# A change to a kernel

A Trainium2 kernel in raw Bass. Each change is traced through the code before it is run; then its result is given, and at the end why.

## The inputs

From the reference program:

~~~python
D_MODEL = 1024
BATCH = 1
SEQ = 256
DEPTH = 2
SB_HEADS = 8
SB_HEAD_DIM = D_MODEL // SB_HEADS
SB_WIDTH = SB_HEADS * SB_HEAD_DIM
SB_BLOCK = 128
S5_WIDTH = D_MODEL // 2
S5_GROUP = 16
S5_GROUPS = S5_WIDTH // S5_GROUP
S5_STATE = 64
S5_DT_MIN = 1e-3
S5_DT_MAX = 1e-1
EVEN_IN = 4 * SB_WIDTH + 2 * S5_WIDTH
EVEN_MIX = SB_WIDTH + S5_WIDTH
GLA_HEADS = 4
GLA_KEY = D_MODEL // 2
GLA_VAL = D_MODEL
GLA_DK = GLA_KEY // GLA_HEADS
GLA_DV = GLA_VAL // GLA_HEADS
GLA_RANK = 16
GLA_TAU = 16.0
GLA_CHUNK = 64
ODD_IN = 2 * GLA_KEY + 2 * GLA_VAL + GLA_RANK
N_EVEN = (DEPTH + 1) // 2
N_ODD = DEPTH // 2
EPS = 1e-6
ATT_PATTERNS = ((128, 1), (512, 4), (2048, 16))
N_ATT_GROUPS = 3
ATT_HEADS_PER_GROUP = 4
ATT_HEAD_DIM = 128
ATT_QKV = N_ATT_GROUPS * ATT_HEADS_PER_GROUP * ATT_HEAD_DIM
ATT_OUT = ATT_HEADS_PER_GROUP * ATT_HEAD_DIM
ATT_BLOCK = 128
RET_HEADS = 4
RET_QK_DIM = D_MODEL // RET_HEADS
RET_V_DIM = D_MODEL // RET_HEADS
RET_QK = RET_HEADS * RET_QK_DIM
def setup_inputs(seed=0):
    out = dict(first_inputs(seed))
    for name, value in second_inputs(seed + 1).items():
        if name != "x":
            out[name + "_2"] = value
    return out
def setup_inputs(seed=0):
    import zlib
    import numpy as np
    out = dict(_drawn_inputs(seed))
    spreads = {}
    factors = {'even_norm_g': 3.888,
     'sb_q_norm_g': 8.0,
     'sb_k_norm_g': 8.0,
     's5_lambda_re': 64.0,
     's5_lambda_im': 38.144,
     's5_log_dt': 39.336,
     's5_b_re': 54.432,
     's5_b_im': 55.984,
     's5_c_re': 54.288,
     's5_c_im': 53.336,
     's5_b_glu': 8.0,
     'odd_norm_g': 2.777,
     'gla_b_gate': 2.793,
     'gla_o_norm_g': 5.865,
     'norm_w_2': 8.0,
     'b_ada_2': 8.0,
     'ret_gn_w_2': 8.0,
     'final_norm_w_2': 32.703}
    for name, (base, spread) in spreads.items():
        noise = np.random.default_rng([zlib.crc32(name.encode()), seed]).standard_normal(out[name].shape)
        drawn = base * np.exp(spread * noise) if base else spread * noise
        out[name] = __import__('jax').numpy.asarray(drawn.astype(out[name].dtype))
    for name, factor in factors.items():
        out[name] = (out[name] * factor).astype(out[name].dtype)
    return out
~~~

## The kernel

This version passes the check below. Parts that the changes do not touch are left out, as marked.

~~~python
import math
from contextlib import ExitStack
import numpy as np
import concourse.bass as bass
from concourse import mybir
F32 = mybir.dt.float32
F32R = mybir.dt.float32r
I32 = mybir.dt.int32
ALU = mybir.AluOpType
ACT = mybir.ActivationFunctionType
AX = mybir.AxisListType.X
P = 128
KP = 2
NRAW, NHL = 5, 3
AHEAD = 2
# ... lines 16 to 38 left out
    def of(self, *key):
        return self.sem, self.value[key]
# ... lines 41 to 43 left out
    def wait_ge(self, sem, value):
        if self.seen.get(sem.name, 0) < value:
            self.seen[sem.name] = value
            self.eng.wait_ge(sem, value)
# ... lines 48 to 51 left out
    def mark(self, events, *key):
        events.count += 1
        assert events.value[key] == events.count, (events.sem.name, key, events.value[key], events.count)
        self.prev = (events.sem, events.count)
        return events.sem, 1
# ... lines 57 to 100 left out
UNSCALED = (1,)
def program(nc, t, out):
    ctx = ExitStack()
    with ctx:
# ... lines 105 to 108 left out
        def events(name, keys):
            return Events(sem(name), keys)
        X = sb("X", [P, 2, 1024])
        HTh, HTl = sb("HTh", [P, 8, 256], F32R), sb("HTl", [P, 8, 256], F32R)
# ... lines 113 to 117 left out
        TK = sb("TK", [P, 2, 2, 512])
        CI = sb("CI", [P, 256])
# ... lines 120 to 126 left out
        IDENT, ONES = CI[:, 0:128], CI[:, 128:256]
        HN = TK[:, :, :, :].rearrange("p a b c -> p a (b c)")
# ... lines 129 to 138 left out
            def take(self, *dims):
                n = int(np.prod(dims))
                a = AR[:, self.at:self.at + n]
                self.at += n
                assert self.at <= ARW, self.at
                if len(dims) == 2:
                    a = a.rearrange("p (a b) -> p a b", a=dims[0])
                elif len(dims) == 3:
                    a = a.rearrange("p (a b c) -> p a b c", a=dims[0], b=dims[1])
                return a
# ... lines 149 to 156 left out
        co, at = {}, 0
# ... lines 158 to 162 left out
        QT, KT = A0.take(8, 256), A0.take(8, 256)
# ... lines 164 to 175 left out
        TC, TS = A0.take(16, 64), A0.take(16, 64)
# ... lines 177 to 200 left out
        Acols, Bcols = [cols(8) for _ in range(2)], [cols(8) for _ in range(2)]
# ... lines 202 to 226 left out
        HN32 = flat(OR).rearrange("p (a b) -> p a b", a=8)
# ... lines 228 to 248 left out
        def group(name, kind, w, c0, n, ks, lhs, into, first=True, final=True):
# ... lines 250 to 268 left out
        for name, c0 in L0_ORDER:
# ... lines 270 to 277 left out
        for name, c0, n in L1_ORDER:
# ... lines 279 to 287 left out
        H0 = [len(pieces), len(pieces) + 108]
# ... lines 289 to 304 left out
        NP = len(pieces)
# ... lines 306 to 330 left out
        HI, LO = events("hi", range(NP)), events("lo", range(NP))
# ... lines 332 to 336 left out
        before = {n: ring[i - NHL] for i, n in enumerate(ring) if i >= NHL}
# ... lines 338 to 341 left out
        def w_in(n):
            w = KP * pieces[n]["n"]
            return (RAW[:, n % NRAW, 0:w],) + tuple(x[:, 0:w] for x in parts(n))
        made = {2 * n - 1: [n + AHEAD] for n in range(1, NP - AHEAD)}
# ... lines 346 to 352 stand in the diff
            return s_raw[n % NRAW], 16 * (n // NRAW + 1)
        l_x = [sem(f"l_x{i}") for i in range(2)]
        (l_cols, l_ci, l_cr, l_pos, l_br, l_tri, l_sbm, l_gm, l_res, l_wg, l_atm, l_dec, l_g0, l_g1,
         l_fw, l_cb, l_u4) = (sem(n) for n in ("l_cols l_ci l_cr l_pos l_br l_tri l_sbm l_gm l_res l_wg l_atm l_dec "
# ... lines 357 to 363 left out
        done, bank_of = {}, {}
        def side(*name):
            return side_done, done[name]
        L2, H4 = range(2), range(4)
        ROWS = events("rows", [1])
        SUMSQ = events("sumsq", [(0, 0), (0, 1)] + [(l, ti, n) for l in range(1, 5) for ti in L2 for n in L2])
        RSTD = events("rstd", [(l, ti) for l in range(5) for ti in L2 if (l, ti) != (1, 0)])
        HN_V = events("hn_v", [(l, ti) for l in (0, 2, 3) for ti in L2])
        HN_P, HN_A = events("hn_p", [(0, ti) for ti in L2]), events("hn_a", [(l, ti) for l in (2, 3) for ti in L2])
        TURNS = ([(0, ti, 2 * q + r) for q in L2 for ti in L2 for r in L2]
# ... lines 374 to 381 stand in the diff
        GA = events("gemm_act", [(n, ti) for n in ("u", "v0", "v1", "gv0", "gv1") for ti in L2]
                    + [(n, l, i, ti) for l in L2 for n, i, _ in H_ORDER if n in ("qa", "ka", "va", "vr")
                       for ti in L2])
# ... lines 385 to 390 left out
        turned = ([("sb", 0, 0), ("sb", 0, 2), ("sb", 1, 0), ("sb", 1, 2), ("glu", 0), ("glu", 2)]
# ... lines 392 to 394 left out
        YT_HI, YT_LO = events("yt_hi", turned), events("yt_lo", turned)
# ... lines 396 to 400 left out
        SB_Z = events("sb_z", [(b, h) for b in L2 for h in H4])
        SB_LN = events("sb_ln", [(b, i) for b in L2 for i in L2])
        SB_SP = events("sb_sp", [(b, i) for b in L2 for i in L2])
        SB_W = events("sb_w", [(b, h) for b in L2 for h in H4])
# ... lines 405 to 414 left out
        S5_M2 = events("s5_m2", [(q, r) for q in H4 for r in L2])
        S5_IN = events("s5_in", [(x, q) for q in H4 for x in ("a1", "a2", "c1", "c2")])
        S5_G = events("s5_g", L2)
        S5_H = events("s5_h", H4)
        S5_Y = events("s5_y", H4)
        GELU_A = events("gelu_a", [("sq", 0), ("sq", 1), ("th", 0), ("th", 1), ("hi", 0), ("hi", 1)])
        GELU_V = events("gelu_v", [("u", 0), ("u", 1), ("y", 0), ("y", 1), ("lo", 0), ("lo", 1)])
# ... lines 422 to 426 left out
        MOD = events("mod", [(0, "c"), (0, 4), (1, "c"), (0, 5), (1, 4), (1, 5)])
# ... lines 428 to 457 left out
        def tensor_program():
# ... lines 459 to 461 left out
            def take(name, freed_by, hold=False):
                count[0] += 1
                while count[0] % 4 in held:
                    count[0] += 1
                b = count[0] % 4
                if b in free:
                    pe.wait_ge(*free[b])
                free[b] = freed_by
                if hold:
                    held.add(b)
                bank_of[name] = B[b]
                return B[b]
            def told(*name):
                count[1] += 1
                done[name] = count[1]
                return side_done, 1
# ... lines 478 to 530 left out
            def split_half(n, ti):
# ... lines 532 to 542 left out
                for c in range(KP):
# ... lines 544 to 548 left out
                    else:
                        pe.wait_ge(*HT_LO.of(layer_of(p["group"]), ti, k // 2))
# ... lines 551 to 584 left out
            for n in groups:
                if n in ("o0a", "o0b", "o0d"):
                    ready[n] = lambda k: [YT_LO.of("sb", k // 4, k % 4 // 2 * 2)]
                elif n == "glu":
                    ready[n] = lambda k: [GELU_V.of("lo", k // 2)]
# ... lines 590 to 597 left out
                elif n[0] == "o2":
                    ready[n] = lambda k, l=n[1]: [YT_LO.of("mrg", l, k // 2 * 2)]
                elif n[0] == "close":
                    ready[n] = lambda k, l=n[1] - 2: [YT_LO.of("mrg", l, k // 2 * 2)]
# ... lines 602 to 608 stand in the diff
                else:
                    pe.wait_ge(*((HN_A if l else HN_P) if q else HN_V).of(l, ti))
                for j in range(4):
                    c = 512 * q + 128 * j
                    ins = nc.tensor.transpose(ps[:, 128 * j:128 * j + 128], (X if l in UNSCALED else HN)[:, ti, c:c + 128],
# ... lines 614 to 627 stand in the diff
                if part == 0:
                    ps = take(("near",), S5_NEAR.of("k"), hold=True)
                    pe.wait_ge(*S5_P.of("dd"))
                    nc.tensor.matmul(ps[:, :], IDENT[0:32, :], DD.rearrange("p a b -> p (a b)"), start=True, stop=False,
                                     skip_group_check=True)
                    pe.wait_ge(*S5_BLOCK.of("him"))
                ps = bank_of["near",]
# ... lines 635 to 638 left out
                if part == 3:
                    ins.then_inc(*told("near"))
            def s5_turn(q):
                if q == 1:
                    held.clear()
                for r in range(2):
                    ps = take(("m2", q, r), S5_M2.of(q, r))
                    for j in range(4):
                        ins = nc.tensor.transpose(ps[:, 128 * j:128 * j + 128], H[r][:, 4 * q + j, :], IDENT)
                    ins.then_inc(*told("m2", q, r))
            def s5_in(q):
# ... lines 650 to 657 left out
                ins.then_inc(*told("s5in", q))
            def s5_out(q):
# ... lines 660 to 667 left out
                ins.then_inc(*told("s5y", q))
# ... lines 669 to 691 left out
            def sb_values(b):
# ... lines 693 to 695 left out
                for h in range(4):
# ... lines 697 to 699 left out
                    if h == 3:
                        ins.then_inc(*told("sbo", b, 0))
                    nc.tensor.matmul(ps[1][:, c], Z[:, h, 128:256], v[:, 0, :], start=True, stop=False)
                    ins = nc.tensor.matmul(ps[1][:, c], Z[:, h, 256:384], v[:, 1, :], start=False, stop=True)
                    if h == 3:
                        ins.then_inc(*told("sbo", b, 1))
# ... lines 706 to 718 left out
            def gla_rank():
# ... lines 720 to 723 left out
                ins.then_inc(*told("rt"))
            def gla_gate():
                for h2 in range(2):
# ... lines 727 to 733 left out
                    ins.then_inc(*told("la", h2))
            def gla_keys(ti):
# ... lines 736 to 739 left out
                ins.then_inc(*told("kd", ti))
            def gla_scores(ti):
# ... lines 742 to 747 left out
                ins.then_inc(*told("gs", ti))
            def gla_states(c):
                ti, pr = c // 2, slice(64 * (c % 2), 64 * (c % 2) + 64)
                for h2 in range(2):
# ... lines 752 to 758 left out
                    ins.then_inc(*told("gst", c, h2))
            def gla_values(ti, h2):
# ... lines 761 to 773 left out
                ins.then_inc(*told("go", ti, h2))
# ... lines 775 to 779 left out
            def att_scores(l, h):
# ... lines 781 to 788 left out
                ins.then_inc(*told("as", l, h))
            def att_turn(l, h):
                pe.wait_ge(*ATT_P.of(l, h, 1))
                for i in range(3):
# ... lines 793 to 796 left out
                    ins.then_inc(*told("ap", l, h, i))
            def att_values(l, h):
# ... lines 799 to 811 left out
                ins.then_inc(*told("ao", l, h))
# ... lines 813 to 817 left out
            def ret_scores(l, h):
# ... lines 819 to 826 left out
                ins.then_inc(*told("rs", l, h))
            def ret_values(l, h):
# ... lines 829 to 834 left out
                nc.tensor.matmul(ps[:, 256:512], ATD[:, 256:384], v[:, 1, :], start=False, stop=True).then_inc(
                    *told("ro", l, h))
            def ret_turn(l, c):
                ps = take(("yt", "ret", l, c), YT_LO.of("ret", l, c))
                pe.wait_ge(*RET_G.of(l, 1))
                turn_into(ps, lambda ti, j: OR[:, ti, 128 * (c + j):128 * (c + j) + 128]).then_inc(
                    *told("yt", "ret", l, c))
            def mrg_turn(l, c):
                ps = take(("yt", "mrg", l, c), YT_LO.of("mrg", l, c))
                pe.wait_ge(*MRG.of(l, c // 4, 1))
                turn_into(ps, lambda ti, j: M[:, ti, 128 * (c + j):128 * (c + j) + 128]).then_inc(
                    *told("yt", "mrg", l, c))
            for q in range(2):
                for ti in range(2):
                    norm_turn(0, ti, q)
            for time in range(2 * groups["zr"]["at"]):
# ... lines 851 to 853 left out
                if time in AT_TURN1:
                    norm_turn(1, *AT_TURN1[time])
# ... lines 856 to 870 left out
                    sb_values(AT_SB_VALUES.index(time))
                for b, c in AT_SB_TURN.get(time, ()):
                    sb_turn(b, c)
                if time == AT_GLU + 3:
# ... lines 875 to 880 stand in the diff
                if time == AT_GLA["gate"]:
                    gla_gate()
                if time in AT_GLA["keys"]:
                    gla_keys(AT_GLA["keys"].index(time))
# ... lines 885 to 889 left out
                    gla_values(*divmod(AT_GLA["values"].index(time), 2))
                if time in AT_GLA["turn"]:
                    gla_turn(AT_GLA["turn"][time])
# ... lines 893 to 898 stand in the diff
                    if time in AT_ATT["scores"]:
                        att_scores(l, AT_ATT["scores"].index(time))
                    if time in AT_ATT["turn"]:
# ... lines 902 to 917 left out
        def scalar_program():
            def copy(out_, ps, **kw):
                return nc.scalar.activation(out_, ps, ACT.Copy, **kw)
            def hi(n):
                raw, wh, _ = w_in(n)
                act.wait_ge(*raw_landed(n))
                if n in before:
                    act.wait_ge(*read(before[n]))
                copy(wh, raw).then_inc(*act.mark(HI, n))
            def yt_hi(c, *name):
                act.wait_ge(*S5_H.of(3))
                act.wait_ge(*side("yt", *name))
                copy(YTh[:, c:c + 2, :], pair(bank_of[("yt",) + name])).then_inc(*act.mark(YT_HI, *name))
            def yt_hi_scaled(dst, c, scale, *name):
                act.wait_ge(*side("yt", *name))
                ps = pair(bank_of[("yt",) + name])
                copy(dst[:, c, :], ps[:, 0, :], scale=scale(0))
                copy(dst[:, c + 1, :], ps[:, 1, :], scale=scale(1)).then_inc(*act.mark(YT_HI, *name))
            def scaled(l, ti):
                act.wait_ge(*RSTD.of(l, ti))
                copy(HN[:, ti, 512:1024], X[:, ti, 512:1024], scale=NR[l][:, ti:ti + 1]).then_inc(
                    *act.mark(HN_A, l, ti))
# ... lines 940 to 965 stand in the diff
                elif n == 1:
                    act.wait_ge(*RES_V.of(l, ti, "x", 1))
                else:
                    act.wait_ge(*RES_P.of(l, ti))
                i = 2 * n + ti
                nc.scalar.activation(TK[:, ti, n, :], X[:, ti, 512 * n:512 * n + 512], ACT.Square,
# ... lines 972 to 977 stand in the diff
                    turned(l, 0, 1)
                    square(l - 1, 0, 1)
                    hi(n0)
                    hi(n0 + 1)
                    turned(l, 1, 0)
                    turned(l, 1, 1)
                    turned(l, 0, 2)
                    turned(l, 0, 3)
                    turned(l, 1, 2)
                    turned(l, 1, 3)
# ... lines 988 to 1007 stand in the diff
                act.wait_ge(*tile(name, ti))
                events_ = TH2 if isinstance(name, tuple) else TH
                nc.scalar.activation(dst, ps, ACT.Tanh, scale=scale).then_inc(
                    *act.mark(events_, *((name if isinstance(name, tuple) else (name,)) + (ti,))))
            def bank_out(dst, ps, name, ti, **kw):
                act.wait_ge(*tile(name, ti))
                copy(dst, ps, **kw).then_inc(*act.mark(GA, *((name if isinstance(name, tuple) else (name,)) + (ti,))))
            def head_sums(name):
# ... lines 1016 to 1019 left out
                for ti in range(2):
                    act.wait_ge(*tile(name, ti))
                    for h in range(4):
                        c, k = slice(128 * h, 128 * h + 128), 8 * (i % 2) + 4 * ti + h
# ... lines 1024 to 1027 left out
                for ti in range(2):
                    act.wait_ge(*squared[ti])
                    copy(TK[:, i % 2, ti, :], gbank(name, ti)[:, :]).then_inc(*act.mark(HEAD_SQ, name, ti))
            def evac0(name):
# ... lines 1032 to 1034 left out
                for ti in range(2):
# ... lines 1036 to 1046 left out
                    elif name == "glu":
                        act.wait_ge(*tile(name, ti))
                        act.wait_ge(*GB_V.of("b"))
                        for k in range(2):
                            i = 2 * ti + k
                            ins = nc.scalar.activation(GY[:, i, :], bank_of["glu", ti][:, 256 * k:256 * k + 256], ACT.Tanh,
                                                       scale=0.5, bias=gbh[:, i:i + 1])
                        ins.then_inc(*act.mark(GLU_A, ti))
            def sb_log(b, time):
# ... lines 1056 to 1066 left out
                elif step < 4:
                    act.wait_ge(*sb_step[i])
                    nc.scalar.activation(s4[:, half[i]], s4[:, half[i]], ACT.Exp, scale=-1.0).then_inc(*act.tick())
                    sb_step[i] = act.prev
                else:
                    act.wait_ge(*sb_step[i])
                    nc.scalar.activation(s4[:, half[i]], s4[:, half[i]], ACT.Ln, bias=1.0).then_inc(
# ... lines 1074 to 1108 left out
            def s5_turned(q):
                act.wait_ge(*S5_BLOCK.of("im"))
                for r in range(2):
                    act.wait_ge(*side("m2", q, r))
                    copy(flat(M2[q][:, r, :, :]), bank_of["m2", q, r][:, :]).then_inc(*act.mark(S5_M2, q, r))
# ... lines 1114 to 1120 left out
            def gelu(time):
                y = flat(UT)
                for i in range(2):
# ... lines 1124 to 1127 left out
                    if time == AT_GELU["tanh"]:
                        act.wait_ge(*GELU_V.of("u", i))
                        nc.scalar.activation(S2[:, c], S2[:, c], ACT.Tanh, scale=math.sqrt(2 / math.pi)).then_inc(
                            *act.mark(GELU_A, "th", i))
                    if time == AT_GELU["hi"]:
                        act.wait_ge(*GELU_V.of("y", i))
                        copy(YTh[:, 8 + 2 * i:10 + 2 * i, :], UT[:, 2 * i:2 * i + 2, :]).then_inc(
                            *act.mark(GELU_A, "hi", i))
            def gla_log(step):
# ... lines 1137 to 1147 left out
                elif step == 2:
                    act.wait_ge(*act.prev)
                    nc.scalar.activation(flat(EG), flat(EG), ACT.Exp, scale=-1.0).then_inc(*act.tick())
                else:
                    act.wait_ge(*act.prev)
                    nc.scalar.activation(flat(EG), flat(EG), ACT.Ln, bias=1.0).then_inc(*act.mark(GLA_LA, "ln"))
            def gla_decays():
                act.wait_ge(*GLA_SC.of("g"))
                nc.scalar.activation(flat(EG), flat(EI), ACT.Exp, scale=1 / 16).then_inc(*act.mark(GLA_E, 1))
                act.wait_ge(*GLA_SC.of("d"))
                nc.scalar.activation(flat(ED), flat(ED), ACT.Exp, scale=1 / 16).then_inc(*act.mark(GLA_E, 2))
                nc.scalar.activation(flat(EI), flat(EI), ACT.Exp, scale=-1 / 16).then_inc(*act.mark(GLA_E, 3))
            def gla_values(ti, h2):
# ... lines 1161 to 1169 left out
                copy(O1[:, ti, 512 * h2:512 * h2 + 512], ps[:, :], scale=NR[1][:, ti:ti + 1]).then_inc(*act.mark(GLA_O, ti, h2))
                act.prev = junk
            def evac1(name):
                for ti in range(2):
                    ps = gbank(name, ti)
                    if name == "zr":
                        act.wait_ge(*tile(name, ti))
                        act.wait_ge(*ROWS.of(1))
                        copy(R16[:, ti, :], ps[:, 320:336], scale=NR[1][:, ti:ti + 1]).then_inc(*act.mark(GLA_R, ti))
# ... lines 1179 to 1185 left out
            def evac2(name):
                kind, l, i = name
                for ti in range(2):
# ... lines 1189 to 1202 left out
                    else:
# ... lines 1204 to 1210 left out
                        nc.scalar.activation(T12[:, ti, :], ps[:, :], ACT.Tanh, scale=0.5).then_inc(
# ... lines 1212 to 1218 left out
            def att_turned(l, h):
                for i in range(3):
                    act.wait_ge(*side("ap", l, h, i))
                    copy(PT[:, 384 * i:384 * i + 384], bank_of["ap", l, h, i][:, 0:384]).then_inc(
# ... lines 1223 to 1236 left out
            nc.scalar.activation(dt, co["log_dt"], ACT.Exp).then_inc(*act.mark(S5_A, "dt"))
            act.wait_ge(*S5_V.of("er"))
            nc.scalar.activation(er, er, ACT.Exp).then_inc(*act.mark(S5_A, "er"))
            for time in range(2 * groups["zr"]["at"] - 6):
                if time in ENDS:
                    evac0(ENDS[time])
                if time == 1:
                    act.wait_ge(*S5_V.of("angle"))
                    nc.scalar.activation(tmp, th, ACT.Sin, scale=0.5).then_inc(*act.mark(S5_A, "half"))
                    nc.scalar.activation(sn, th, ACT.Sin).then_inc(*act.mark(S5_A, "sin"))
                if time in AT_SB_EXP:
# ... lines 1248 to 1250 left out
                    nc.scalar.activation(z, z, ACT.Exp, scale=-1.0).then_inc(*act.mark(SB_EXP, b, i))
                if time in AT_HEAD_TURN:
                    key, c = AT_HEAD_TURN[time]
                    act.wait_ge(*side("ht", key, c))
                    dst, scale = (QT, gqs) if key[0] == "q" else (KT, co["sb_k_g"])
# ... lines 1256 to 1258 left out
                    copy(dst[:, k:k + 2, :], pair(bank_of["ht", key, c]), scale=scale).then_inc(
                        *act.mark(HEAD_T, key, c))
                for b in range(2):
                    if 0 <= time - AT_SB_LN[b] < 6:
                        sb_log(b, time)
                    if time == AT_SB_VALUES[b]:
                        for ti in range(2):
                            act.wait_ge(*side("sbo", b, ti))
                            copy(YB[b][:, ti, :], bank_of["sbo", b, ti][:, :]).then_inc(*act.mark(SB_O, b, ti))
                if time == AT_SB_VALUES[1]:
                    nc.scalar.activation(cact, co["c"], ACT.Tanh, scale=0.5).then_inc(*act.mark(CACT, "th"))
                if time == AT_CB:
                    act.wait_ge(*side("sbo", 1, 1))
                    act.wait_ge(l_cb, 16)
                    nc.scalar.activation(DOT0[:, 1, :], CB[:, :], ACT.Tanh, scale=0.5).then_inc(*act.mark(CACT, "row"))
# ... lines 1274 to 1285 left out
                if time in AT_GLU_OUT:
# ... lines 1287 to 1289 left out
                    copy(YTh[:, 8 + 2 * i:10 + 2 * i, :], GY[:, 2 * i:2 * i + 2, :]).then_inc(
# ... lines 1291 to 1294 left out
            for time in range(2 * groups["zr"]["at"], 2 * H0[0] - 6):
# ... lines 1296 to 1300 left out
                if time == AT_GLA["rank"]:
                    act.wait_ge(*side("rt"))
                    copy(RT[0:16, :], bank_of["rt",][0:16, 0:256]).then_inc(*act.mark(GLA_RT, "rt"))
# ... lines 1304 to 1307 left out
                if time in AT_GLA["keys"]:
                    ti = AT_GLA["keys"].index(time)
                    act.wait_ge(*side("kd", ti))
                    copy(KD[:, ti, :], bank_of["kd", ti][:, :]).then_inc(*act.mark(GLA_KD, ti))
# ... lines 1312 to 1323 left out
            for l in range(2):
                next_layer(2 + l)
                act.wait_ge(*GNH_V.of(l))
                for step in range(210):
# ... lines 1328 to 1330 left out
                    if l == 0 and step == AT_ANGLE["sin"]:
                        act.wait_ge(*ROT_V.of("angle"))
                        nc.scalar.activation(OR[:, 0, 256:512], OR[:, 0, 0:256], ACT.Sin, scale=0.5).then_inc(
# ... lines 1334 to 1339 left out
                    if step in AT_ATT["values"]:
                        h = AT_ATT["values"].index(step)
                        act.wait_ge(*side("ao", l, h))
                        copy(ATTB[:, :, 128 * h:128 * h + 128],
                             bank_of["ao", l, h][:, 0:256].rearrange("p (a b) -> p a b", a=2)).then_inc(
# ... lines 1345 to 1348 left out
                    if step in AT_RET["values"]:
# ... lines 1350 to 1352 left out
                        copy(OR[:, :, 256 * h:256 * h + 256], pair(bank_of["ro", l, h])).then_inc(
# ... lines 1354 to 1359 left out
                    for n in made.get(time, ()):
                        if n in held and step > 10:
                            act.wait_ge(*side("rs", l, 3))
# ... lines 1363 to 1366 left out
            def finish(ti, n):
# ... lines 1368 to 1370 left out
                copy(xs, xs, scale=NR[4][:, ti:ti + 1]).then_inc(*act.mark(FIN_A, ti, n))
# ... lines 1372 to 1380 left out
        def vector_program():
            vt, ts, stt = nc.vector.tensor_tensor, nc.vector.tensor_scalar, nc.vector.scalar_tensor_tensor
            def lo(n):
                raw, wh, wl = w_in(n)
                dve.wait_ge(*HI.of(n))
                vt(wl, raw, wh.bitcast(F32), ALU.subtract).then_inc(*dve.mark(LO, n))
# ... lines 1387 to 1397 left out
            def rstd8(y, ss, inv):
                v, i, h, z = (x[:, 0:y.shape[1]] for x in (rs_v, rs_i, rs_h, rs_z))
                ts(v, ss, inv, EPS, ALU.mult, ALU.add).then_inc(*dve.tick())
                dve.wait_ge(*dve.prev)
                ts(i.bitcast(I32), v.bitcast(I32), 1, None, ALU.logical_shift_right).then_inc(*dve.tick())
                first = dve.prev
                ts(h, v, -0.5, 0.0, ALU.mult, ALU.add).then_inc(*dve.tick())
                dve.wait_ge(*first)
                ts(y.bitcast(I32), i.bitcast(I32), -1.0, MAGIC, ALU.mult, ALU.add).then_inc(*dve.tick())
# ... lines 1407 to 1413 left out
            def rstd(l, ti):
                both = isinstance(ti, slice)
                k = ti if both else slice(ti, ti + 1)
# ... lines 1417 to 1419 left out
                if l == 0:
                    dve.wait_ge(*SUMSQ.of(0, ti))
                    ts(h, NSS[0][:, k], -0.5 * inv, -0.5 * EPS, ALU.mult, ALU.add).then_inc(*dve.tick())
                elif both:
# ... lines 1424 to 1426 left out
                    ts(h, e, -0.5 * inv, -0.5 * EPS, ALU.mult, ALU.add).then_inc(*dve.tick())
                else:
                    dve.wait_ge(*SUMSQ.of(l, ti, 0))
                    ts(e, NSS[l][:, k], -0.5 * inv, -0.5 * EPS, ALU.mult, ALU.add).then_inc(*dve.tick())
                    dve.wait_ge(*dve.prev)
                    dve.wait_ge(*SUMSQ.of(l, ti, 1))
                    ts(h, NSS[l][:, 2 + ti:3 + ti], -0.5 * inv, e, ALU.mult, ALU.add).then_inc(*dve.tick())
                dve.wait_ge(*dve.prev)
                ts(y.bitcast(I32), h.bitcast(I32), -0.5, MAGIC_H, ALU.mult, ALU.add).then_inc(*dve.tick())
# ... lines 1436 to 1446 left out
            def rows(l):
                dve.wait_ge(*RSTD.of(l, 1))
                if l == 1:
                    vt(R2, NR[1], NR[1], ALU.mult)
                ts(HR[l], NR[l], 0.5, None, ALU.mult).then_inc(*dve.mark(ROWS, l))
            def scaled(l, ti):
                dve.wait_ge(*RSTD.of(l, ti))
                ts(HN[:, ti, 0:512], X[:, ti, 0:512], NR[l][:, ti:ti + 1], None, ALU.mult).then_inc(
                    *dve.mark(HN_V, l, ti))
# ... lines 1456 to 1464 stand in the diff
                rows = slice(128 * ti, 128 * ti + 128)
                dve.wait_ge(*HT_HI.of(l, ti, r | 1 if l < 2 else r))
                if l < 2:
                    a, ps = co[("even_g", "odd_g")[l]], bank_of["nt", l, ti, r // 2]
                    for k in (2 * r, 2 * r + 1):
                        j = k % 4
                        ins = stt(HTl[:, k, rows], ps[:, 128 * j:128 * j + 128], a[:, k:k + 1],
                                  HTh[:, k, rows].bitcast(F32), ALU.mult, ALU.subtract)
                else:
                    c = slice(2 * r, 2 * r + 2)
                    ins = vt(HTl[:, c, rows], HN32[:, c, rows], HTh[:, c, rows].bitcast(F32), ALU.subtract)
                ins.then_inc(*dve.mark(HT_LO, l, ti, r))
# ... lines 1477 to 1482 stand in the diff
                    turned(l, 0, 1)
                    residual(l - 1, 1, 0)
                    lo(n0)
                    lo(n0 + 1)
                    residual(l - 1, 1, 1)
                    turned(l, 1, 0)
                    turned(l, 1, 1)
                    turned(l, 0, 2)
                    turned(l, 0, 3)
                    turned(l, 1, 2)
# ... lines 1493 to 1518 stand in the diff
                key = (name if two else (name,)) + (ti,)
                dve.wait_ge(*(TH2 if two else TH).of(*key))
                stt(dst, dst, 1.0, ps, ALU.add, ALU.mult).then_inc(*dve.mark(SILU2 if two else SILU, *key))
            def sincos(x, tmp, angle, part=None):
                if part in (None, 0):
                    ts(tmp, x, 1.0 / (2 * math.pi), RND, ALU.mult, ALU.add).then_inc(*dve.tick())
                    dve.wait_ge(*dve.prev)
                    ts(tmp, tmp, -RND, 0.0, ALU.add, ALU.add).then_inc(*dve.tick())
# ... lines 1527 to 1532 left out
                if part in (None, 2):
                    dve.wait_ge(*turns[0])
                    ts(x, x, 3.1415925, -3.1415925, ALU.min, ALU.max).then_inc(*dve.mark(angle, "angle"))
            turns = [None]
            def angle_step(i):
# ... lines 1538 to 1542 left out
                elif i == 1:
                    dve.wait_ge(*turns[0])
                    ts(x, tmp, co["theta"], None, ALU.mult).then_inc(*dve.tick())
# ... lines 1546 to 1549 left out
            def cos_of(c, tmp, half, ends, key):
# ... lines 1551 to 1553 left out
                ts(c, c, -2.0, 1.0, ALU.mult, ALU.add).then_inc(*dve.mark(ends, key))
# ... lines 1555 to 1602 left out
            def s5_factor():
                lr, li, ni = co["lam_re"], co["lam_im"], LP[:, 1, 0, :]
                dve.wait_ge(*S5_V.of("lp"))
                ts(nr, LP[:, 0, 0, :], -1.0, None, ALU.add).then_inc(*dve.tick())
# ... lines 1607 to 1673 left out
            def s5_table(v):
                m = 1 << v
                cb, sb_ = (PW[:, v + 1, k, :].unsqueeze(2).to_broadcast([P, 16, m]) for k in range(2))
                c0, s0 = TC[:, :, 0:m], TS[:, :, 0:m]
# ... lines 1678 to 1686 left out
                vt(x1, c0, cb, ALU.mult).then_inc(*dve.tick())
# ... lines 1688 to 1690 left out
                vt(y2, c0, sb_, ALU.mult).then_inc(*dve.tick())
# ... lines 1692 to 1716 left out
            def gelu(time):
                y = flat(UT)
                for i in range(2):
                    c = slice(512 * i, 512 * i + 512)
                    if time == AT_GELU["cube"]:
                        dve.wait_ge(*GELU_A.of("sq", i))
                        ts(S2[:, c], S2[:, c], 0.044715, 1.0, ALU.mult, ALU.add).then_inc(*dve.tick())
                        dve.wait_ge(*dve.prev)
                        vt(S2[:, c], S2[:, c], y[:, c], ALU.mult).then_inc(*dve.mark(GELU_V, "u", i))
                    if time == AT_GELU["y"]:
# ... lines 1727 to 1729 left out
                        ts(y[:, c], S2[:, c], 0.5, None, ALU.mult).then_inc(*dve.mark(GELU_V, "y", i))
                    if time == AT_GELU["lo"]:
                        k = slice(8 + 2 * i, 10 + 2 * i)
                        dve.wait_ge(*GELU_A.of("hi", i))
# ... lines 1734 to 1750 left out
            def sb_weights(b, h):
                dve.wait_ge(*side("sbw", b, h))
                vt(Z[:, h, :], bank_of["sbw", b, h][:, 0:384], Z[:, h, :], ALU.subtract).then_inc(*dve.mark(SB_W, b, h))
# ... lines 1754 to 1760 left out
            def dot(l, i):
# ... lines 1762 to 1767 left out
                if i == 15:
                    dve.wait_ge(*DOT.of(l, 15))
                    stt(Acols[l], Acols[l], 1.0, co[f"norm_w{l}"], ALU.add, ALU.mult).then_inc(*dve.mark(MOD, l, "c"))
            def ada_out(l, cg):
# ... lines 1772 to 1774 left out
                vt(g, bank_of["ada", l, cg][:, :], g, ALU.add).then_inc(*dve.mark(MOD, l, cg))
# ... lines 1776 to 1805 left out
            def gla_scores(ti):
# ... lines 1807 to 1809 left out
                nc.vector.copy_predicated(ST[:, ti, :], GM.bitcast(I32), bank_of["gs", ti][:, :]).then_inc(
# ... lines 1811 to 1870 left out
            def att_scores(l, h):
# ... lines 1872 to 1881 left out
                ts(NM[h], MX[h], -1.0, None, ALU.mult).then_inc(*dve.mark(ATT_NM, l, h))
# ... lines 1883 to 1892 left out
            def ret_decay(l, h):
                dve.wait_ge(*side("rs", l, h))
# ... lines 1895 to 1919 left out
            def residual(l, ti, n):
                x = X[:, ti, 512 * n:512 * n + 512]
                dve.wait_ge(*closed(l, ti, n))
                if l < 2:
                    ps = G[groups[("o0a", "o0b")[n] if l == 0 else ("o1", n)]["into"][ti]]
                    vt(x, ps[:, :], x, ALU.add).then_inc(*dve.mark(RES_V, l, ti, n))
                    return
                l -= 2
                gate, g = (GATE1 if l else GATE0), (T12, G2)[n]
                dve.wait_ge(*MOD.of(l, 5))
                dve.wait_ge(*MRG.of(l, 1, 1))
                ps = G[groups["o2", l, n]["into"][ti]]
                vt(g[:, ti, :], ps[:, :], gate[:, 512 * n:512 * n + 512], ALU.mult).then_inc(
                    *dve.mark(RES_V, 2 + l, ti, "r", n))
                if n:
                    dve.wait_ge(*RES_V.of(2 + l, ti, "r", 1))
                    vt(x, x, G2[:, ti, :], ALU.add).then_inc(*dve.mark(RES_V, 2 + l, ti, "x", 1))
# ... lines 1937 to 1946 left out
            ts(gqs, co["sb_q_g"], 128.0 ** -0.5, None, ALU.mult).then_inc(*dve.mark(GQS, "q"))
            ts(gbh, co["s5_bg"], 0.5, None, ALU.mult).then_inc(*dve.mark(GB_V, "b"))
            dve.wait_ge(*S5_A.of("dt"))
            vt(th, co["lam_im"], dt, ALU.mult).then_inc(*dve.tick())
            angle = dve.prev
            vt(er, co["lam_re"], dt, ALU.mult).then_inc(*dve.mark(S5_V, "er"))
            for time in range(2 * groups["zr"]["at"] - 6):
# ... lines 1954 to 1990 left out
                if time == AT_SB_VALUES[1]:
                    dve.wait_ge(*CACT.of("th"))
                    stt(cact, cact, 1.0, co["c"], ALU.add, ALU.mult).then_inc(*dve.tick())
                    dve.wait_ge(*dve.prev)
                    ts(cact, cact, 0.5, None, ALU.mult).then_inc(*dve.mark(CACT_V, "c"))
# ... lines 1996 to 2011 left out
            ts(go, co["gla_o_g"], 0.5, None, ALU.mult).then_inc(*dve.mark(GO, "g"))
# ... lines 2013 to 2042 left out
            for l in range(2):
                next_layer(2 + l)
                ts(GNH[l], co[f"gn{l}"], 0.5, None, ALU.mult).then_inc(*dve.mark(GNH_V, l))
# ... lines 2046 to 2108 left out
            ts(xs, xs, NR[4][:, 1:2], None, ALU.mult).then_inc(*dve.mark(FIN_V, 1, 0))
        def pool_program():
# ... lines 2111 to 2131 left out
            def s5_tables():
# ... lines 2133 to 2135 left out
                gtt(DD, IDENT[0:32, 0:32].unsqueeze(1).to_broadcast([32, 16, 32]),
                    co["s5_dk"][0:32, :].unsqueeze(2).to_broadcast([32, 16, 32]), ALU.mult).then_inc(
# ... lines 2138 to 2389 left out
    for name, re, im, turned in (("s5_b", "s5_b_re", "s5_b_im", False), ("s5_c", "s5_c_re", "s5_c_im", True)):
# ... lines 2391 to 2414 left out
~~~

## The check

Each version is built for the chip and then run in the instruction-level simulator with its race detector on. The run must end, and the outputs must be finite and agree with the reference within bounds. A version can fail by a data race, a semaphore race, a deadlock, NaN or inf, wrong values, a read of memory that it has not written, or a refusal by the build. The simulator fills memory that was never written with NaN and refuses most reads of bytes that still belong to an earlier tile.

## Change 1, to the kernel above

~~~diff
--- before.py
+++ after.py
@@ -346,7 +346,7 @@
         for l in STAND:
             c0 = groups["close", l]["at"]
             made[2 * c0 - 5], made[2 * c0 - 3] = [c0, c0 + 1], [c0 + 2, c0 + 3]
-            made[2 * c0 - 1], made[2 * c0 + 1] = [c0 + 4], [c0 + 5]
+            made[2 * c0 - 1], made[2 * c0 + 1] = [c0 + 4], []
             for i in range(1, 6):
                 made[2 * (c0 + i) + 1] = []
         def raw_landed(n):
@@ -374,8 +374,8 @@
                  + [(1, ti, 2 * q + r) for q in L2 for ti in L2 for r in L2]
                  + [(l, ti, r) for l in (2, 3) for ti in L2 for r in H4])
         HT_HI, HT_LO = events("ht_hi", TURNS), events("ht_lo", TURNS)
-        HN_B, HN_D = (events(f"hn_{e}", [(l, ti, r) for l in (2, 3) for ti in L2 for r in rs])
-                      for e, rs in (("b", (0, 1)), ("d", (2, 3))))
+        HN_B = events("hn_b", [(l, ti, r) for l in (2, 3) for ti in L2 for r in H4 if ti or r])
+        HN_D = events("hn_d", [(l, ti, r) for l in (2, 3) for ti in L2 for r in H4])
         RES_V = events("res_v", [(l, ti, n) for l in L2 for ti in L2 for n in L2]
                        + [(l, ti, x, n) for l in (2, 3) for ti in L2 for x, n in (("r", 0), ("r", 1), ("x", 1))])
         RES_P = events("res_p", [(l, ti) for l in (2, 3) for ti in L2])
@@ -602,7 +602,7 @@
                 else:
                     ready[n] = lambda k, l=layer_of(n): [HT_LO.of(l, 1, k // 2)]
             def norm_turn(l, ti, q):
-                ps = take(("nt", l, ti, q), (HT_LO if l < 2 else HN_D if q else HN_B).of(l, ti, 2 * q + 1))
+                ps = take(("nt", l, ti, q), (HT_LO if l < 2 else HT_HI).of(l, ti, 2 * q + 1))
                 pe.wait_ge(l_ci, 16)
                 if l in UNSCALED:
                     pe.wait_ge(*(RES_V.of(l - 1, ti, q) if l else (l_x[ti], 16)))
@@ -614,14 +614,11 @@
                                               IDENT)
                 ins.then_inc(*told("nt", l, ti, q))
             def open_layer(l, first):
-                if l not in UNSCALED:
-                    for q in range(2):
-                        norm_turn(l, 0, q)
                 for i in range(2 * OPEN[l]):
                     half(first + i)
                     if l in UNSCALED and i == 0:
                         norm_turn(l, 1, 1)
-                    if l not in UNSCALED and i == 3:
+                    if l not in UNSCALED and i == 2:
                         for q in range(2):
                             norm_turn(l, 1, q)
             def s5_near(part):
@@ -875,6 +872,9 @@
                     held.clear()
             open_layer(1, 2 * groups["zr"]["at"])
             for time in range(2 * groups["zr"]["at"] + 2 * OPEN[1], 2 * H0[0]):
+                if time == 2 * H0[0] - 1:
+                    for q in range(2):
+                        norm_turn(2, 0, q)
                 half(time)
                 if time == AT_GLA["rank"]:
                     gla_rank()
@@ -893,6 +893,9 @@
             for l in range(2):
                 open_layer(2 + l, 2 * H0[l])
                 for time in range(2 * OPEN[2 + l], 216):
+                    if l == 0 and time == 215:
+                        for q in range(2):
+                            norm_turn(3, 0, q)
                     half(2 * H0[l] + time)
                     if time in AT_ADA_SUM[l]:
                         ada_sum(l, AT_ADA_SUM[l][time])
@@ -940,26 +943,26 @@
             def turned(l, ti, r):
                 ps = bank_of["nt", l, ti, r // 2]
                 rows = slice(128 * ti, 128 * ti + 128)
-                if l > 1 and r > 1:
-                    act.wait_ge(*HN_D.of(l, ti, r))
-                else:
+                if l < 2:
                     act.wait_ge(*side("nt", l, ti, r // 2))
                     for k in (2 * r, 2 * r + 1):
                         j = k % 4
-                        if l < 2:
-                            ins = copy(HTh[:, k, rows], ps[:, 128 * j:128 * j + 128],
-                                       scale=co[("even_g", "odd_g")[l]][:, k:k + 1])
-                        else:
-                            act.wait_ge(*MOD.of(l - 2, "c"))
-                            ins = nc.scalar.activation(HN32[:, k, rows], ps[:, 128 * j:128 * j + 128], ACT.Identity,
-                                                       scale=Acols[l - 2][:, k:k + 1], bias=Bcols[l - 2][:, k:k + 1])
-                    if l > 1:
-                        ins.then_inc(*act.mark(HN_B, l, ti, r))
-                        act.wait_ge(*HN_B.of(l, ti, r))
-                if l > 1:
-                    c = slice(2 * r, 2 * r + 2)
-                    ins = copy(HTh[:, c, rows], HN32[:, c, rows])
-                ins.then_inc(*act.mark(HT_HI, l, ti, r))
+                        ins = copy(HTh[:, k, rows], ps[:, 128 * j:128 * j + 128],
+                                   scale=co[("even_g", "odd_g")[l]][:, k:k + 1])
+                    ins.then_inc(*act.mark(HT_HI, l, ti, r))
+                    return
+                c = slice(2 * r, 2 * r + 2)
+                act.wait_ge(*HN_D.of(l, ti, r))
+                if ti or r:
+                    act.wait_ge(*HN_B.of(l, ti, r))
+                copy(HTh[:, c, rows], HN32[:, c, rows]).then_inc(*act.mark(HT_HI, l, ti, r))
+            def affine(l, ti, r):
+                k, j = 2 * r, 2 * r % 4
+                act.wait_ge(*side("nt", l, ti, r // 2))
+                act.wait_ge(*MOD.of(l - 2, "c"))
+                nc.scalar.activation(HN32[:, k, 128 * ti:128 * ti + 128], bank_of["nt", l, ti, r // 2][:, 128 * j:128 * j + 128],
+                                     ACT.Identity, scale=Acols[l - 2][:, k:k + 1],
+                                     bias=Bcols[l - 2][:, k:k + 1]).then_inc(*act.mark(HN_B, l, ti, r))
             def square(l, ti, n):
                 if l < 2:
                     act.wait_ge(*RES_V.of(l, ti, n))
@@ -972,6 +975,9 @@
                                      accum_out=NSS[l + 1][:, i:i + 1]).then_inc(*act.mark(SUMSQ, l + 1, ti, n))
             def next_layer(l):
                 n0 = (0, 54, H0[0], H0[1])[l]
+                if l not in UNSCALED:
+                    hi(n0 + 1)
+                    hi(n0 + 2)
                 square(l - 1, 0, 0)
                 if l in UNSCALED:
                     turned(l, 0, 0)
@@ -988,20 +994,23 @@
                     hi(n0 + 2)
                     return
                 square(l - 1, 0, 1)
-                hi(n0 + 2)
+                hi(n0 + 3)
                 scaled(l, 0)
+                if l == 2:
+                    square(l - 1, 1, 0)
                 turned(l, 0, 0)
-                if l < 3:
-                    square(l - 1, 1, 0)
-                turned(l, 0, 1)
-                turned(l, 0, 2)
-                turned(l, 0, 3)
                 if l == 3:
                     square(l - 1, 1, 0)
+                affine(l, 0, 1)
+                turned(l, 0, 1)
+                affine(l, 0, 2)
+                turned(l, 0, 2)
                 square(l - 1, 1, 1)
-                hi(n0 + 3)
+                affine(l, 0, 3)
+                turned(l, 0, 3)
                 scaled(l, 1)
                 for r in range(4):
+                    affine(l, 1, r)
                     turned(l, 1, r)
                 hi(n0 + 4)
             def silu_half(name, dst, ps, ti, scale=0.5):
@@ -1456,9 +1465,9 @@
             def affine(l, ti, r):
                 dve.wait_ge(*side("nt", l, ti, r // 2))
                 dve.wait_ge(*MOD.of(l - 2, "c"))
-                for k in (2 * r, 2 * r + 1):
+                for k in (2 * r + 1,) if ti or r else (0, 1):
                     c = 128 * (k % 4)
-                    ins = ts(HN32[:, k, 128 * ti:128 * ti + 128], bank_of["nt", l, ti, 1][:, c:c + 128],
+                    ins = ts(HN32[:, k, 128 * ti:128 * ti + 128], bank_of["nt", l, ti, r // 2][:, c:c + 128],
                              Acols[l - 2][:, k:k + 1], Bcols[l - 2][:, k:k + 1], ALU.mult, ALU.add)
                 ins.then_inc(*dve.mark(HN_D, l, ti, r))
             def turned(l, ti, r):
@@ -1477,6 +1486,8 @@
             def next_layer(l):
                 n0 = (0, 54, H0[0], H0[1])[l]
                 residual(l - 1, 0, 0)
+                if l not in UNSCALED:
+                    lo(n0 + 1)
                 residual(l - 1, 0, 1)
                 if l in UNSCALED:
                     turned(l, 0, 0)
@@ -1493,26 +1504,24 @@
                     turned(l, 1, 3)
                     lo(n0 + 2)
                     return
+                lo(n0 + 2)
                 rstd(l, 0)
                 scaled(l, 0)
                 residual(l - 1, 1, 0)
-                residual(l - 1, 1, 1)
+                for r in range(3):
+                    affine(l, 0, r)
                 turned(l, 0, 0)
-                affine(l, 0, 2)
                 affine(l, 0, 3)
                 turned(l, 0, 1)
-                lo(n0 + 2)
+                residual(l - 1, 1, 1)
                 turned(l, 0, 2)
-                turned(l, 0, 3)
+                lo(n0 + 3)
                 rstd(l, 1)
                 scaled(l, 1)
-                lo(n0 + 3)
-                turned(l, 1, 0)
-                affine(l, 1, 2)
-                turned(l, 1, 1)
-                affine(l, 1, 3)
-                turned(l, 1, 2)
-                turned(l, 1, 3)
+                turned(l, 0, 3)
+                for r in range(4):
+                    affine(l, 1, r)
+                    turned(l, 1, r)
                 lo(n0 + 4)
             def silu(name, dst, ps, ti):
                 two = isinstance(name, tuple)
~~~

### Trace

1. The hunks in order:
 - `made[2*c0+1]` loses `c0+5`.
 - `HN_B` is keyed by every (l, ti, r) except (l,0,0), and `HN_D` by all of them.
 - The bank of `norm_turn` for l≥2 is freed by `HT_HI(l,ti,2q+1)`.
 - `open_layer` no longer turns ti=0, and ti=1 is turned after i==2.
 - `norm_turn(2,0,q)` now stands before half `2*H0[0]-1`, and `norm_turn(3,0,q)` before half 215.
 - ACT `turned` now only copies HN32 to HTh, and a new ACT `affine` reads one 128-column piece of the `nt` bank.
 - ACT `next_layer` moves its `hi`, `square` and `affine` calls.
 - DVE `affine` reads bank `r//2`: columns for k=2r+1, or k=0 and 1 at (0,0).
 - DVE `next_layer` is reordered, with `lo(n0+1)` and `lo(n0+2)` moved.

2. Piece counting. The base rule gives `2n-1 -> [n+2]`. The STAND lines set c0..c0+4, and the loop over i=1..5 empties the entries for c0+4..c0+8. If n0=c0+4, the old `next_layer` supplied c0+6, c0+7 and c0+8, which are n0+2, n0+3 and n0+4. The new one supplies n0+1 to n0+4, and `made` no longer gives c0+5=n0+1. On ACT the order is hi(n0+1), hi(n0+2), hi(n0+3), hi(n0+4). On DVE it is lo of the same four in the same order. Each is marked once and ascending, so the assert in `mark` holds. The value of STAND is left out.

3. Event orders. `HN_B` keys for one l are (0,1),(0,2),(0,3),(1,0)..(1,3). ACT calls affine at (0,1), (0,2), (0,3), then r=0..3 with ti=1, so they are equal. `HN_D` keys are (0,0)..(0,3),(1,0)..(1,3). DVE runs range(3), then 3, then ti=1 in order, also equal. `HT_HI` and `HT_LO` keep ascending r within ti. `SUMSQ` stays (0,0),(0,1),(1,0),(1,1) for both l=2 and l=3. No builder assert fires here.

4. Coverage of HN32. For ti=0, r=0, DVE writes k=0 and k=1. For r=1, ACT writes k=2 and DVE k=3. For r=3, ACT writes k=6 and DVE k=7. For ti=1, r=0, ACT writes k=0 and DVE k=1. All eight columns are written once. The ACT copy waits `HN_D.of(l,ti,r)` and, where ACT wrote, `HN_B.of(l,ti,r)`. DVE `turned` waits `HT_HI.of(l,ti,r)`, which comes after both. The data dependencies close. The source columns also match: j=2r%4 on ACT and c=128*(k%4) on DVE.

5. Is a bank reused too early? `take` now waits `HT_HI(l,ti,2q+1)`. ACT issues that copy after waiting both affine events of r=2q+1, and after those of r=2q in its earlier `turned`. All six or so readers of the bank have finished. The next PE write is ordered.

6. Cross-engine waits in `next_layer(2)`. DVE does residual(1,0,0), lo(n0+1), residual(1,0,1), lo(n0+2), rstd(2,0), scaled(2,0). ACT does hi(n0+1), hi(n0+2), the two squares, hi(n0+3), scaled(2,0). PE then turns ti=0 and runs the last half. DVE residual(1,1,0) waits for an earlier half, and ACT square(1,1,0) for the residual. DVE affines 0..2 follow, and ACT turned(2,0,0) needs only HN_D(2,0,0). DVE turned(0,1) needs ACT affine(0,1) and its copy, which stand before ACT square(1,1,1). The residual(1,1,1) comes after DVE turned(0,1). No cycle shows among these.

7. Do the earlier `hi` calls form a cycle? `hi` waits `read(before[n])` if `n` is in `before`, and hi(n0+2) and hi(n0+3) both stand before ACT scaled(2,0), which PE needs before half 2*H0[0]-1. If `before` names the piece read by that last half, or n0, PE and ACT wait on each other. `before` comes from `ring[i - NHL]`. The definition of `ring` and of the held pieces is left out, so this stays an open possibility and is not counted as found.

8. Who reads the `nt` bank at the same time? In layer 2, bank ("nt",2,0,0) holds k=0..3. DVE issues affine(2,0,0) reading columns 0:256, then at once affine(2,0,1) reading 384:512. Its waits are `side("nt", l, ti, r // 2)` and `MOD`. ACT issues turned(2,0,0), which waits HN_D(2,0,0), then affine(2,0,1) reading 256:384. Its waits are the same `side` event and `MOD`. Does anything order ACT's k=2 read against DVE's k=3 read? HN_D(2,0,0) fires when k=1 is done, and DVE k=3 is next on its queue. ACT waits for neither HN_D(2,0,1) nor any later DVE event before its read, and DVE does not wait HN_B. The two reads are unordered, both over 128 partitions of one 2 KiB bank.

9. Is that permitted, both being reads? The Trainium skill's PSUM page states that ScalarE and VectorE accesses to one bank and quadrant at the same time raise `PSUM_COLLISION`. It includes read against read and disjoint columns, with wrong data returned. Two different column pieces therefore do not save it.

10. How did the earlier lines keep the engines apart? The old ACT branch read the bank for r=0,1 (q=0), and DVE affine read `bank_of["nt", l, ti, 1]` for r=2,3 (q=1), so the banks were disjoint. For l<2, DVE waits `HT_HI.of(l, ti, r | 1 ...)`, meaning all ACT reads of the bank are done. For r=0 that is more than the data needs, and it is exactly what bank ordering needs. The change removes the bank split and adds no such wait.

11. Other trips. At (2,0,2), ACT reads bank q=1 columns 0:128 and DVE reads 128:256, each after `side` only; ACT's preceding wait reaches HN_D(2,0,1), not HN_D(2,0,2). At ti=1, r=0, ACT affine reads k=0 and DVE affine k=1 of bank ("nt",2,1,0). Both start from the same PE event, with no wait between them. Layer 3 repeats this. The fault does not depend on one lucky schedule, since no chosen interleaving carries an ordering edge.

12. Legality of the new operands. ACT Identity with [P,1] scale and bias reads PSUM and writes fp32 SBUF. DVE tensor_scalar has one PSUM input and two fp32 pointer scalars. Both forms were already in use, and `Acols` and `Bcols` are guarded by `MOD`. Nothing here is refused.

13. Weighing. Data, event counts and bank reuse close. The `ring` question of step 7 remains possible but rests on lines left out. The printed lines do show ACT and DVE reading the same `nt` bank with no order, first at affine(2,0,1). The forecast is that the race check reports a PSUM bank conflict between ScalarE and VectorE; a deadlock through `before` is the second candidate.

Verdict before the run: it fails with a data race (chance of passing: 19 in 100).

### Result

The version failed with a data race.

~~~text
PsumBankConflict: PSUM bank conflict (core 0): Activation READ(B3) and the earlier DVE READ(B3) both use PSUM bank 7, partitions 0-31, and nothing orders them: the earlier instruction is DVE instruction #473 and engine Activation is only synchronized with DVE instructions through #472.
Prior Instruction I-8844 : DVE TensorScalarPtr out=[dt.float32@AR_set+19456:[[25664, 128], [1, 128]]] in=[dt.float32@B3_set+384:[[512, 128], [1, 128]], dt.float32@SM_set+568:[[952, 128], [1, 1]], dt.float32@SM_set+584:[[952, 128], [1, 1]]] op0=AluOpType.mult reverse0=False op1=AluOpType.add reverse1=False apply_transpose=False is_tensor_scalar_addr=False is_scalar_tensor_tensor=False is_tensor_tensor_scan=False negate_second_output=False  update:S[hn_d]++1
Current Instruction I-6990 : ACT Activation wait:S[mod]>=1 out=[dt.float32@AR_set+19200:[[25664, 128], [1, 128]]] in=[dt.float32@B3_set+256:[[512, 128], [1, 128]], dt.float32@SM_set+583:[[952, 128], [1, 1]], dt.float32@SM_set+567:[[952, 128], [1, 1]], 0] func=ActivationFunctionType.Identity  update:S[hn_b]++1
~~~

## Trying a fix

Step 8 found it: DVE #473 is `affine(2,0,1)` reading B3 columns 384:512, while ACT reads 256:384, synchronized only through #472, `HN_D(2,0,0)`. ACT must wait for DVE's reads of each bank, including step 11's places; on `ti=1`, `HT_HI` orders the next DVE read.

~~~diff
--- before.py
+++ after.py
@@ -959,4 +959,5 @@
             def affine(l, ti, r):
                 k, j = 2 * r, 2 * r % 4
+                act.wait_ge(*HN_D.of(l, ti, r if ti else r | 1))
                 act.wait_ge(*side("nt", l, ti, r // 2))
                 act.wait_ge(*MOD.of(l - 2, "c"))
~~~

For `ti=0`, ACT reads a bank after both DVE affines there; DVE `affine(l,0,3)` needs only `HT_HI(l,0,0)`, already issued. For `ti=1`, ACT follows the same `r`, and DVE `turned` waits for ACT's copy before the next affine, so no cycle forms; using `r | 1` there would deadlock. Event counts stay. The remaining risk is the left-out `ring`, where earlier `hi` calls might still block, or a hidden race elsewhere. Chance of passing: 83 in 100.

The patched version passed the check.

The run confirms that, with ACT behind DVE's reads, no conflict or deadlock shows in the simulator. The patch cures the fault and gives up the two engines' overlap inside one bank. "ACT must wait" is too strong: the opposite order, or separate banks, would also separate the reads. "needs only `HT_HI(l,0,0)`" omits `side` and `MOD`, which DVE's `affine` waits for too.

## Why change 1 failed

The rule is the one on the Trainium skill's PSUM page: two engines may not access one bank and quadrant at the same time, reads included. Before the change, in layers 2 and 3, the split by `r // 2` gave each engine its own bank.

A run on a chip would be harmed whenever the reads overlap: the page measures such reads raising `PSUM_COLLISION` and mostly returning wrong data. No chip run of this kernel is shown.

The trace in hindsight. The trace's forecast was right, and step 8 decided it, naming the exact pair k=2 and k=3.

A false detail is in step 5: "All six or so readers of the bank have finished". In layers 2 and 3 each `nt` bank has four affine reads, k=4q to 4q+3. The conclusion about reuse stands. Step 1's "ACT `turned` now only copies HN32 to HTh" holds for layers 2 and 3 alone; for `l < 2` it still copies from the bank. Step 11's "each after `side` only" omits the wait for `MOD`, which does not order the two reads.

Step 7's doubt about `ring` and `before` rested on left-out lines. The patched version leaves the `hi` calls and their order as change 1 set them, adds only a wait, and ran to the end. An added wait cannot break a cycle, so the run rules that deadlock out. Step 6 rested partly on the left-out `closed`, and step 2 on a supposed n0=c0+4. The further pairs in step 11 follow from the code but were not reported, since the failing run stopped at the first.

To carry over. When a change lets two of TensorE, ScalarE and VectorE use one PSUM bank, check that every cross-engine pair of accesses to the same quadrant of that bank is ordered, even reads of disjoint columns; otherwise order them or put them in different banks or quadrants.
